# A change to a kernel

A Trainium2 kernel in raw Bass. Each change is traced through the code before it is run; then its result is given, and at the end why.

## The inputs

From the reference program:

~~~python
D_MODEL = 1024
BATCH = 1
SEQ = 256
DEPTH = 1
MEM_LEN = 256
EPS = 1e-6
LRU_WIDTH = 512
LRU_BLOCKS = 8
LRU_BLOCK = LRU_WIDTH // LRU_BLOCKS
CONV_WIDTH = 4
LRU_C = 8.0
MLA_HEADS = 8
QK_NOPE = 64
QK_ROPE = 32
QK_HEAD = QK_NOPE + QK_ROPE
V_DIM = 64
Q_LORA = 256
KV_LORA = 128
MLA_WIDTH = MLA_HEADS * V_DIM
ROPE_THETA = 10000.0
Q_BLOCK = 128
MIX_WIDTH = LRU_WIDTH + MLA_WIDTH
OFF_Y = LRU_WIDTH
OFF_CQ = 2 * LRU_WIDTH
OFF_CKV = OFF_CQ + Q_LORA
OFF_KR = OFF_CKV + KV_LORA
IN_COLS = OFF_KR + QK_ROPE
MEM_HEADS = 4
MEM_HEAD_DIM = 128
MEM_WIDTH = MEM_HEADS * MEM_HEAD_DIM
D_FF = 2816
FFN_CONV = 3
DEPTH_2 = 2
HEAD_DIM = 64
N_ATTN_HEADS = D_MODEL // HEAD_DIM
N_DIFF_HEADS = N_ATTN_HEADS // 4
DIL_GROUPS = ((128, 1), (512, 4), (2048, 16))
HEADS_PER_DIL = (N_ATTN_HEADS - N_DIFF_HEADS) // len(DIL_GROUPS)
N_DIL_HEADS = HEADS_PER_DIL * len(DIL_GROUPS)
DIL_WIDTH = N_DIL_HEADS * HEAD_DIM
DIFF_QK_DIM = HEAD_DIM // 2
DIFF_V_WIDTH = N_DIFF_HEADS * HEAD_DIM
def setup_inputs(seed=0):
    out = dict(first_inputs(seed))
    for name, value in second_inputs(seed + 1).items():
        if name != "x":
            out[name + "_2"] = value
    return out
def setup_inputs(seed=0):
    import zlib
    import numpy as np
    out = dict(_drawn_inputs(seed))
    spreads = {}
    factors = {'lru_b_a': 8.0,
     'lru_b_i': 8.0,
     'mem_attn_norm': 6.776,
     'mem_norm': 3.802,
     'mem_q_norm': 3.429,
     'mem_k_norm': 3.421,
     'ffn_conv_b': 3.707,
     'attn_norm_2': 2.848,
     'dil_q_gain_2': 8.0,
     'dil_k_gain_2': 8.0,
     'diff_q_gain_2': 8.0,
     'diff_k_gain_2': 5.434,
     'diff_lambda_q2_2': 6.539,
     'diff_lambda_k2_2': 2.824,
     'diff_out_gain_2': 24.886,
     'hgrn_norm_2': 33.785,
     'hgrn_out_gain_2': 109.476,
     'ffn_norm_2': 8.0,
     'moe_norm_2': 7.232}
    for name, (base, spread) in spreads.items():
        noise = np.random.default_rng([zlib.crc32(name.encode()), seed]).standard_normal(out[name].shape)
        drawn = base * np.exp(spread * noise) if base else spread * noise
        out[name] = __import__('jax').numpy.asarray(drawn.astype(out[name].dtype))
    for name, factor in factors.items():
        out[name] = (out[name] * factor).astype(out[name].dtype)
    return out
~~~

## The kernel

This version passes the check below. Parts that the changes do not touch are left out, as marked.

~~~python
import math
import numpy as np
import concourse.bass as bass
from concourse import mybir
F32 = mybir.dt.float32
I32 = mybir.dt.int32
U32 = mybir.dt.uint32
ALU = mybir.AluOpType
ACT = mybir.ActivationFunctionType
AX = mybir.AxisListType.X
P = 128
S = 256
WORK = 13312
TT = S // P
D = 1024
KD = D // P
EPS = 1e-6
HALF = 512
UNIT = 2048
RAW = 7
SPLIT = 3
LRU_W = 512
LC = LRU_W // P
Q_LORA, KV_LORA, ROPE = 256, 128, 32
HEADS, NOPE, QK, VD = 8, 64, 96, 64
TAIL = Q_LORA + KV_LORA + ROPE
D_FF = 2816
FT = D_FF // P
# ... lines 29 to 31 left out
HG_HEADS, CHUNK = 8, 64
NE, FE = 8, 3584
ECH = FE // HALF
# ... lines 35 to 38 left out
    at, out = 0, {}
# ... lines 40 to 58 left out
UNITS_AT, N_FIXED = offsets([("w_in", 4), ("w_in_tail", 2), ("w_mem_kv", 4), ("w_uq", 1), ("w_ukv", 1), ("w_out", 4),
# ... lines 60 to 63 left out
FIRST_RAW = N_FIXED % RAW
# ... lines 65 to 73 left out
NORMS = ["attn_norm", "mem_norm", "mem_attn_norm", "ffn_norm", "attn_norm_2", "ffn_norm_2", "hgrn_norm_2", "moe_norm_2"]
def build(nc, units_d, consts_d, cols_d, rows_d, moe_gain_d, lru_w_d, x_d, mem_d, pos_d, out_d):
    def sb(name, shape, dt=F32):
        return nc.alloc_sbuf_tensor(name, [P] + shape, dt)
    raw = sb("raw", [RAW, UNIT])
# ... lines 79 to 88 stand in the diff
    cols = sb("cols", [N_COLS])
    rows = sb("rows", [N_ROWS])
    pos = sb("pos", [TT], I32)
    small = sb("small", [416])
    work_at = nc.sbuf_base
    work = sb("work", [WORK])
    work_r = nc.alloc_sbuf_tensor_at("work_r", [P, WORK], F32R, offset=work_at)
    work_b = nc.alloc_sbuf_tensor_at("work_b", [P, 2 * WORK], mybir.dt.bfloat16, offset=work_at)
    ps = nc.alloc_psum_tensor("ps", [P, 8, HALF], F32)
# ... lines 98 to 102 left out
    def area(at, *shape, of=None):
        n = int(np.prod(shape))
        assert at + n <= WORK
        v = (work if of is None else of)[:, at:at + n]
        if len(shape) == 2:
            v = v.rearrange("p (a b) -> p a b", a=shape[0])
        if len(shape) == 3:
            v = v.rearrange("p (a b c) -> p a b c", a=shape[0], b=shape[1])
        return v
    def const(name, n, at=0):
        return consts[:, CONST[name] + at:CONST[name] + at + n]
    def col(name, c, n=1):
        return cols[:, COLS[name] + c:COLS[name] + c + n]
    def row(name, n):
        return rows[:, ROWS[name]:ROWS[name] + n]
    ident = const("ident", P)
# ... lines 119 to 137 left out
    def sem(name):
        shared = place.get(name, (name, 0))[0]
        if shared not in sems:
            sems[shared] = nc.alloc_semaphore(shared)
        return sems[shared]
    def reached(name, value):
        return sem(name), value + place.get(name, (name, 0))[1]
    def tile_of(name, i):
        return reached(name, 3 * (i // TT) + 2 + i % TT)
# ... lines 147 to 186 left out
    apT = [area(12544 + DIST_W * b, DIST_W) for b in range(2)]
    asq = [area(9216, 1024), area(9216, 1024), area(9216, 1024), area(1024, 1024)]
    dsq = area(9216, 512)
    S_BANKS, PT_BANK, O_BANK, QT_BANK = (3, 4), 5, 6, 7
# ... lines 191 to 201 stand in the diff
    xeh, xel = area(4096, KD, P, of=work_r), area(5120, KD, P, of=work_r)
    ehh = [area(8192 + 512 * b, 4, P, of=work_r) for b in range(2)]
    ehl = [area(9216 + 512 * b, 4, P, of=work_r) for b in range(2)]
    eh = [area(10240 + 512 * b, HALF) for b in range(2)]
    esg = area(11264, HALF)
# ... lines 207 to 210 left out
    Gw = junk[:, 0:256].rearrange("p (t s) -> p t s", t=TT)
    slot = const("slot", P)
    block_cm = nc.Block()
    block = block_cm.__enter__()
# ... lines 215 to 221 stand in the diff
    def rows_of(name):
        return area(0, TT, D) if name == "mem_attn_norm" else xn
    def attention_units(stage):
# ... lines 225 to 240 left out
    SCORE_BANK = (0, 1, 6)
    att = {}
    for s, at in ATT_AT.items():
# ... lines 244 to 265 left out
    heads_st = [sb(f"heads_st{i}", [64]) for i in range(3)]
# ... lines 267 to 269 left out
    lbs = {k: tiny(8) for k in ("d", "lb", "one_minus")}
    dec = tiny(32)
# ... lines 272 to 284 left out
    def counted(ins, name, by=1):
        counts[name] = counts.get(name, 0) + by
        ins.then_inc(sem(name), by)
    @block.tensor
    def _(pe):
        newest = [0]
        def unit(n):
            pe.wait_ge(sem("hi_made"), n + 1)
            newest[0] = n
            return wh[:, n % SPLIT, :], wl[:, n % SPLIT, :]
        def rest_made():
            pe.wait_ge(sem("lo_made"), newest[0] + 1)
        def release(n, name):
            released[n] = reached(name, counts[name])
        def split_product(out, terms, first=True, last=True, ready=None, weights="moving", rest=rest_made):
# ... lines 300 to 315 left out
        def by_k(w, k, n):
            return [p[:, 0:k * n].rearrange("p (k n) -> p k n", k=k) for p in w]
        def accumulate(out, pairs, first=True, last=True):
# ... lines 319 to 383 left out
        def feature_major(out, w, c):
            cs = slice(c * P, (c + 1) * P)
            return split_product(out, [(w[0][:, k, cs], w[1][:, k, cs], hTh[:, k, :], hTl[:, k, :]) for k in range(KD)],
                                 ready=tile_ready, weights="stationary")
        def token_major(name, n0, srch, srcl, banks, width=HALF):
# ... lines 389 to 400 left out
        def transposes(stage, blocks, banks, evacuated):
            for g in range(0, len(blocks), 4):
                b = banks[(g // 4) % len(banks)]
                if g // 4 >= len(banks):
                    pe.wait_ge(*reached(evacuated, g // 4 - len(banks) + 1))
                for j, src in enumerate(blocks[g:g + 4]):
                    w = src.shape[-1]
                    ins = nc.tensor.transpose(ps[0:w, b, j * P:(j + 1) * P], src, ident)
                counted(ins, stage)
# ... lines 410 to 571 left out
        def attn_out(n, q):
            w = by_k(unit(at_out + n), 2, D)
            t, h = q // 2, q % 2
            ts, hs = slice(t * P, (t + 1) * P), slice(h * HALF, (h + 1) * HALF)
# ... lines 576 to 686 left out
            attn_out(3, q)
        norm("ffn_norm_2")
        gated("ffn2", UNITS_AT["ffn_gate_up"])
# ... lines 690 to 756 stand in the diff
                                         for k in range(KD)], ready=tile_ready, rest=lambda: None).then_inc(sem("logits"), 1)
        pe.wait_ge(sem("logits_read"), 1)
        for t in range(TT):
            ins = nc.tensor.transpose(ps[:, 6, t * NE:(t + 1) * NE], logitsT[:, t * P:(t + 1) * P], ident[0:NE, 0:NE])
        ins.then_inc(sem("logits"), 1)
        pe.wait_ge(sem("selected"), 1)
        before = const("before", P)
# ... lines 764 to 768 left out
        pe.sem_inc(sem("unit_used"), 3)
# ... lines 770 to 782 left out
        def experts(first, last, again):
            with nc.tensor.Fori(first, last) as e:
# ... lines 785 to 792 left out
                for c in range(ECH + 1):
# ... lines 794 to 819 left out
                    if c > 0:
# ... lines 821 to 830 left out
                        for half in range(2):
                            w = unit_of(("down", d, half))
                            for h in range(2):
                                hs = slice(h * HALF, (h + 1) * HALF)
                                ins = split_product(ps[:, 4 + h, :],
                                                    [(ehh[d % 2][:, 2 * half + k, :], ehl[d % 2][:, 2 * half + k, :],
                                                      w[0][:, k, hs], w[1][:, k, hs]) for k in range(2)],
                                                    first=(d == 0 and half == 0), last=(d == ECH - 1 and half == 1),
# ... lines 839 to 842 left out
        def scatter():
            for i, b in enumerate(ADD_BANKS):
                t, hs = i // 2, slice((i % 2) * HALF, (i % 2 + 1) * HALF)
# ... lines 846 to 877 left out
        head = RAW + FIRST_RAW
# ... lines 879 to 914 left out
    def _(act):
        A = nc.scalar.activation
        made = [0]
        def hi_to(m):
            for n in range(made[0], m):
                act.wait_ge(raw_loaded[n % RAW], 16 * (n // RAW + 1))
                if n >= SPLIT:
                    act.wait_ge(*released[n - SPLIT])
                A(wh[:, n % SPLIT, :], raw[:, n % RAW, :], ACT.Copy).then_inc(sem("hi_made"), 1)
            made[0] = max(made[0], m)
# ... lines 925 to 972 left out
        def oT_high(stage, groups, gain=1.0):
            for g in range(groups):
                act.wait_ge(*reached(stage + "_oT_ps", g + 1))
                A(hTh[:, 2 * g:2 * g + 2, :], ps[:, g, :].rearrange("p (a b) -> p a b", a=2), ACT.Identity,
                  scale=gain).then_inc(sem(stage + "_oT_hi"), 1)
# ... lines 978 to 1001 left out
        A(z, z, ACT.Sigmoid, scale=2.0 * math.sqrt(2.0 / math.pi)).then_inc(sem("gelu_sig"), 1)
# ... lines 1003 to 1128 left out
        at = UNITS_AT["attn_w_in"]
# ... lines 1130 to 1140 left out
        def attn_turned(j, i):
            act.wait_ge(*reached("attn_qkT_ps", 2 * j + i + 1))
            gain = (("dil_q_gain_2", "dil_k_gain_2"), ("diff_q_gain_2", "diff_k_gain_2"))[j == 0][i]
            A((aqT, akT)[i][j], ps[:, QT_BANK, :].rearrange("p (a b) -> p a b", a=2), ACT.Identity,
              scale=col(gain, 0)).then_inc(sem("attn_qkT"), 1)
# ... lines 1146 to 1248 left out
        for f in range(FT + 1):
            if f < FT:
                act.wait_ge(*reached("ffn2_gu", f + 1))
                A(sg[f % 4], ps[:, f % 4, 0:S], ACT.Sigmoid).then_inc(sem("ffn2_gated_sigmoid"), 1)
                hi_to(UNITS_AT["ffn_gate_up"] + f + 4)
            if f >= 1:
                j = f - 1
                act.wait_ge(*reached("ffn2_gated_read", j + 1))
                A(hidh[:, j, :], sg[j % 4], ACT.Copy).then_inc(sem("ffn2_hid_hi"), 1)
        hi_to(UNITS_AT["hgrn_w_in"] + 2)
        A(rh[:], col("moe_w_router_2", 0, KD * NE), ACT.Copy).then_inc(sem("router_hi"), 1)
        norm("hgrn_norm_2", UNITS_AT["hgrn_w_in"] + 3)
# ... lines 1261 to 1271 stand in the diff
                A(gD[:], gB[:, 4 * half:4 * half + 4, :], ACT.Exp).then_inc(sem("hgrn_eq"), 1)
                A(dec[:, 16 * half:16 * half + 16],
                  gB[:, 4 * half:4 * half + 4, :].rearrange("p h (c j) -> p (h c) j", j=CHUNK)[:, :, CHUNK - 1],
                  ACT.Exp).then_inc(sem("hgrn_dec"), 1)
# ... lines 1276 to 1326 stand in the diff
            act.wait_ge(sem("tokens_left"), i + 1)
            A(parts[i][:], tokens[:], ACT.Copy).then_inc(sem("tokens_part"), 1)
        def tokens_high(q, e):
            act.wait_ge(sem("bank7_full"), e * 3 + q + 1)
            A(xeh[:, 4 * q:4 * q + 4, :], ps[:, TOKEN_BANKS[q], :].rearrange("p (a b) -> p a b", a=4), ACT.Copy).then_inc(sem("tokens_hi"), 1)
        def experts(first, last):
            with nc.scalar.Fori(first, last) as e:
                def hi(j):
# ... lines 1335 to 1337 left out
                    A(wh[:, n % SPLIT, :], raw[:, n % RAW, :], ACT.Copy).then_inc(sem("hi_made"), 1)
                def hidden_high(c):
                    act.wait_ge(sem("hidden_transposed"), e * ECH + c + 1)
                    A(ehh[c % 2][:], ps[:, 6, :].rearrange("p (a b) -> p a b", a=4), ACT.Copy).then_inc(sem("hidden_hi"), 1)
# ... lines 1342 to 1382 left out
    def _(dve):
        V = nc.vector
        steps = [0]
        def step(ins):
            ins.then_inc(sem("vector_step"), 1)
            steps[0] += 1
            dve.wait_ge(*reached("vector_step", steps[0]))
# ... lines 1390 to 1392 left out
        def lo_to(m):
            for n in range(made[0], m):
                dve.wait_ge(sem("hi_made"), n + 1)
                V.tensor_tensor(wl[:, n % SPLIT, :], raw[:, n % RAW, :], wh[:, n % SPLIT, :].bitcast(F32),
                                ALU.subtract).then_inc(sem("lo_made"), 1)
            made[0] = max(made[0], m)
        def oT_low(stage, groups, gain=1.0):
            for g in range(groups):
                dve.wait_ge(*reached(stage + "_oT_hi", g + 1))
                V.scalar_tensor_tensor(out=hTl[:, 2 * g:2 * g + 2, :], in0=ps[:, g, :].rearrange("p (a b) -> p a b", a=2),
                                       scalar=gain, in1=hTh[:, 2 * g:2 * g + 2, :].bitcast(F32), op0=ALU.mult,
                                       op1=ALU.subtract).then_inc(sem(stage + "_oT"), 1)
        def norm_rows(name):
            i = NORM_OF[name]
            src = mem if name == "mem_norm" else x
# ... lines 1408 to 1432 left out
        def residual(stage, n, following, bank=4):
            lo_to(following + 1)
            for t in range(TT):
                for h in range(2):
                    dve.wait_ge(*reached(stage, n - 3 + 2 * t + h))
                    xs = x[:, t, h * HALF:(h + 1) * HALF]
                    V.tensor_tensor(xs, ps[:, bank + 2 * t + h, :], xs, ALU.add).then_inc(sem("x_ready"), 1)
# ... lines 1440 to 1508 left out
        step(V.scalar_tensor_tensor(out=sp["p"], in0=sp["p"], scalar=1.0, in1=sp["s"], op0=ALU.add, op1=ALU.mult))
        step(V.tensor_scalar(sp["c"], sp["c"], 0.0, -8.0, ALU.max, ALU.mult))
        V.scalar_tensor_tensor(out=sp["out"], in0=sp["p"], scalar=-16.0, in1=sp["c"], op0=ALU.mult,
                               op1=ALU.add).then_inc(sem("softplus"), 1)
# ... lines 1513 to 1560 left out
        ins = V.reciprocal(ri[1][:, 2, :], ri[1][:, 0, :])
# ... lines 1562 to 1625 left out
        for i, (m, sq, scale) in enumerate(((mq, msq, QK ** -0.5), (mk, msk, 1.0))):
# ... lines 1627 to 1703 left out
        at = UNITS_AT["attn_w_in"]
# ... lines 1705 to 1748 left out
        def out_copied(j):
            _, _, cs = value_of(j)
            dve.wait_ge(*reached("dil_att_weighted", j + 1))
            if j < DIFF_HEADS:
                for t in range(TT):
                    ins = V.tensor_scalar(xn[:, t, cs], ps[:, O_BANK, 64 * t:64 * t + 64], dinv[:, 4 * j + t:4 * j + t + 1],
                                          None, ALU.mult)
            else:
                ins = V.tensor_copy(xn[:, :, cs], ps[:, O_BANK, 0:P].rearrange("p (t c) -> p t c", t=TT))
            ins.then_inc(sem("dil_att_out"), 1)
# ... lines 1759 to 1897 left out
        residual("ffn2_x_change", 14, UNITS_AT["hgrn_w_in"])
        norm_rows("hgrn_norm_2")
        dve.wait_ge(sem("router_hi"), 1)
        V.tensor_tensor(rl[:], col("moe_w_router_2", 0, KD * NE), rh[:].bitcast(F32), ALU.subtract).then_inc(sem("router_lo"), 1)
        V.tensor_tensor(lbs["d"], col("hgrn_lb_logits_2", 8, 8), col("hgrn_lb_logits_2", 0, 8),
# ... lines 1903 to 1928 stand in the diff
        def factors(half, step_):
            hs = slice(4 * half, 4 * half + 4)
            b16 = chunks(gB[:, hs, :])
            if step_ == 0:
                if half == 1:
                    dve.wait_ge(*reached("hgrn_factors", 4))
                V.tensor_tensor(chunks(gD[:]), b16, b16[:, :, CHUNK // 2:CHUNK // 2 + 1].to_broadcast([P, 16, CHUNK]),
                                ALU.subtract).then_inc(sem("hgrn_d1"), 1)
            if step_ == 1:
                dve.wait_ge(*reached("hgrn_eq", 4 * half + 1))
                V.tensor_tensor(gQ[:], gQ[:], gq[:, hs, :], ALU.mult).then_inc(sem("hgrn_factors"), 1)
                dve.wait_ge(*reached("hgrn_eq", 4 * half + 2))
                V.tensor_tensor(gK[:], gK[:], gk[:, hs, :], ALU.mult).then_inc(sem("hgrn_factors"), 1)
                dve.wait_ge(*reached("hgrn_factors", 4 * half + 2))
                dve.wait_ge(*reached("hgrn_eq", 4 * half + 3))
                V.tensor_tensor(gq[:, hs, :], gq[:, hs, :], gD[:], ALU.mult).then_inc(sem("hgrn_factors"), 1)
            if step_ == 2:
                dve.wait_ge(*reached("hgrn_factors", 4 * half + 3))
                V.tensor_tensor(chunks(gD[:]), b16[:, :, CHUNK - 1:CHUNK].to_broadcast([P, 16, CHUNK]), b16,
                                ALU.subtract).then_inc(sem("hgrn_d2"), 1)
            if step_ == 3:
                dve.wait_ge(*reached("hgrn_eq", 4 * half + 4))
                V.tensor_tensor(gk[:, hs, :], gk[:, hs, :], gD[:], ALU.mult).then_inc(sem("hgrn_factors"), 1)
        def out_norm(half, step_):
# ... lines 1953 to 1955 left out
            if step_ == 0:
                sq = gB[:, 4 * half:4 * half + 4, :].rearrange("p a b -> p (a b)").rearrange("p (t h v) -> p t h v", t=TT, v=P)
                dve.wait_ge(*reached("hgrn_o_copied", 2 * (half + 1)))
                step(V.tensor_tensor(sq, heads, heads, ALU.mult))
                step(V.tensor_reduce(st[0], sq.rearrange("p t h v -> p (t h) v"), AX, ALU.add))
                V.tensor_scalar(st[0], st[0], 1.0 / P, EPS, ALU.mult, ALU.add).then_inc(sem("hgrn_ms"), 1)
            else:
                dve.wait_ge(*reached("hgrn_std", half + 1))
# ... lines 1964 to 2012 stand in the diff
        L, rank, s1, s2, tmp = (rt[:, i] for i in range(5))
        dve.wait_ge(sem("logits"), 2)
        step(V.tensor_copy(L, ps[:, 6, 0:TT * NE].rearrange("p (t e) -> p t e", t=TT)))
# ... lines 2016 to 2025 left out
        V.sem_inc(sem("selected"), 1)
# ... lines 2027 to 2032 left out
        step(V.scalar_tensor_tensor(out=tmp, in0=tmp, scalar=1.0, in1=sel, op0=ALU.add, op1=ALU.mult))
# ... lines 2034 to 2074 left out
        def experts(first, last, again):
            with nc.vector.Fori(first, last) as e:
                def lo(j):
# ... lines 2078 to 2110 left out
                for h in range(2):
                    hs = slice(h * HALF, (h + 1) * HALF)
# ... lines 2113 to 2159 left out
def lay_out(a):
# ... lines 2161 to 2167 left out
        elif name in ("mla_q_norm", "mla_k_norm"):
# ... lines 2169 to 2180 left out
    def by_columns(at, w):
        for j in range(w.shape[1] // S):
            put(at + j, k_tiles(w[:, j * S:(j + 1) * S]))
    def by_halves(at, w, width=HALF):
        for j in range(w.shape[1] // width):
            for half in range(2):
                put(at + 2 * j + half, k_tiles(w[half * HALF:(half + 1) * HALF, j * width:(j + 1) * width]))
# ... lines 2188 to 2190 left out
    U = UNITS_AT
# ... lines 2192 to 2201 left out
    for name, gate, up in (("w_up", w_up[:, :D_FF], w_up[:, D_FF:]),
                           ("ffn_gate_up", f["ffn_w_gate_2"][0], f["ffn_w_up_2"][0])):
        for j in range(FT):
            cut = slice(P * j, P * (j + 1))
# ... lines 2206 to 2208 left out
    for j in range(4):
        q0, k0, v0 = (256 * j - 256, 512 + 256 * j, 1280 + 256 * j) if j > 0 else (2304, 2560, 2816)
        qk = np.concatenate([w_attn[:, :, q0:q0 + 256], w_attn[:, :, k0:k0 + 256]], axis=2)
        for u in range(2):
            put(U["attn_w_in"] + 3 * j + u, np.concatenate([qk[k] for k in range(4 * u, 4 * u + 4)], axis=1))
# ... lines 2214 to 2222 stand in the diff
            w = f[f"moe_w_{what}_2"][0, e]
            if what == "down":
                w = w[c * HALF + half * S:c * HALF + (half + 1) * S]
            else:
                w = w[half * HALF:(half + 1) * HALF, c * HALF:(c + 1) * HALF]
# ... lines 2228 to 2235 left out
    def token_major(v):
        return np.ascontiguousarray(v.reshape(TT, P, -1).transpose(1, 0, 2))
# ... lines 2238 to 2253 left out
~~~

## The check

Each version is built for the chip and then run in the instruction-level simulator with its race detector on. The run must end, and the outputs must be finite and agree with the reference within bounds. A version can fail by a data race, a semaphore race, a deadlock, NaN or inf, wrong values, a read of memory that it has not written, or a refusal by the build. The simulator fills memory that was never written with NaN and refuses most reads of bytes that still belong to an earlier tile.

## Change 1, to the kernel above

~~~diff
--- before.py
+++ after.py
@@ -79,10 +79,8 @@
     wh = sb("wh", [SPLIT, UNIT], F32R)
     wl = sb("wl", [SPLIT, UNIT], F32R)
     x = sb("x", [TT, D])
-    hT_at = nc.sbuf_base
     hTh = sb("hTh", [KD, S], F32R)
     hTl = sb("hTl", [KD, S], F32R)
-    hP = nc.alloc_sbuf_tensor_at("hP", [P, KD, S], F32, offset=hT_at)
     xn = sb("xn", [TT, D])
     junk = sb("junk", [HALF])
     consts = sb("consts", [N_CONST])
@@ -191,11 +189,12 @@
     oTh = [area(0, 2, S, of=work_r)] + [hTh[:, 2 * g:2 * g + 2, :] for g in range(3)]
     oTl = [area(512, 2, S, of=work_r)] + [hTl[:, 2 * g:2 * g + 2, :] for g in range(3)]
     gq, gk, gB = area(0, HG_HEADS, S), area(2048, HG_HEADS, S), area(4096, HG_HEADS, S)
-    gv, gg = area(6144, TT, D), area(8192, TT, D)
+    gv = [area(6144 + 1024 * i, TT, HALF) for i in range(2)]
+    gg = [area(2048 * i, TT, HALF) for i in range(2)]
     gD, gQ, gK = area(10240, 4, S), area(11264, 4, S), area(12288, 4, S)
-    kstT = hP[:, 0:4, :]
-    AT = hP[:, 4:8, :].rearrange("p a b -> p (a b)").rearrange("p (h c) -> p h c", h=8)
-    state = junk[:, 0:512].rearrange("p (h v) -> p h v", h=4)
+    kstT, AT = area(8192, 4, S), area(9216, 4, P)
+    state = [junk[:, 0:512].rearrange("p (h v) -> p h v", h=4), area(9728, 4, P)]
+    goTh, goTl = area(4096, 4, S, of=work_r), area(6144, 4, S, of=work_r)
     moe_gain = area(4096, D)
     parts = [work_b[:, 2048 * i:2048 * (i + 1)].rearrange("p (t d) -> p t d", t=TT) for i in range(3)]
     tokens = area(6144, TT, D)
@@ -215,7 +214,7 @@
     ssq, msum, std, rstd = tiny(16), tiny(16), tiny(16), tiny(16)
     n_ssq = {}
     NORM_OF = {n: i for i, n in enumerate(NORMS)}
-    NORM_BANK = {n: 4 if n == "attn_norm_2" else 0 for n in NORMS}
+    NORM_BANK = {n: 4 if n in ("attn_norm_2", "hgrn_norm_2") else 0 for n in NORMS}
     X_AFTER = {"mixer": 4, "memory": 8, "ffn": 12, "attn2": 16, "ffn2": 20, "hgrn": 24}
     NORM_NEEDS = {"mem_attn_norm": 4, "ffn_norm": 8, "attn_norm_2": 12, "ffn_norm_2": 16, "hgrn_norm_2": 20,
                   "moe_norm_2": 24}
@@ -690,67 +689,174 @@
         project_out("ffn2_x_change", UNITS_AT["ffn_w_down"], FT, hidh, hidl,
                     lambda k: pe.wait_ge(*reached("ffn2_hid", k + 1)))
         norm("hgrn_norm_2")
-        for g in range(16):
-            if g % 2 == 0:
-                w = by_k(unit(UNITS_AT["hgrn_w_in"] + g // 2), KD, S)
-            if g >= 8:
-                pe.wait_ge(*reached("hgrn_q_read", g - 7))
-            counted(feature_major(ps[:, g % 8, 0:S], w, g % 2), "hgrn_in")
-            if g % 2 == 1:
-                release(UNITS_AT["hgrn_w_in"] + g // 2, "hgrn_in")
-        for j in range(4):
-            pe.wait_ge(*reached("hgrn_in_read", 2 * j + 2))
-            token_major("hgrn_in2", UNITS_AT["hgrn_w_in"] + 8 + 2 * j, hTh, hTl, (2 * j, 2 * j + 1))
-        for half in range(2):
-            pe.wait_ge(*reached("hgrn_in_read", 16))
-            pe.wait_ge(*reached("hgrn_factors", 4 * half + 3))
+        hg_in, hg_out = UNITS_AT["hgrn_w_in"], UNITS_AT["hgrn_w_out"]
+        def hg_feature(u, c, bank):
+            w = by_k(unit(hg_in + u), KD, S)
+            counted(feature_major(ps[:, bank, 0:S], w, c), "hgrn_in")
+            if c == 1:
+                release(hg_in + u, "hgrn_in")
+        def hg_token(u, half, t, bank):
+            w = by_k(unit(hg_in + u), KD // 2, HALF)
+            ts = slice(t * P, (t + 1) * P)
+            ins = split_product(ps[:, bank, :], [(hTh[:, 4 * half + k, ts], hTl[:, 4 * half + k, ts], w[0][:, k, :], w[1][:, k, :])
+                                                 for k in range(4)], first=(half == 0), last=(half == 1))
+            if half == 1 or t == 1:
+                name = "hgrn_in" if half == 1 else "hgrn_part"
+                counted(ins, name)
+            if t == 1:
+                release(hg_in + u, name)
+        def hg_scores(half, pair):
+            pe.wait_ge(*reached("hgrn_factors", 4 * half + 2))
             if half == 1:
-                pe.wait_ge(*reached("hgrn_state", 12))
+                pe.wait_ge(*reached("hgrn_state", 3))
+            for h in (2 * pair, 2 * pair + 1):
+                for c in range(4):
+                    q0, cs = 64 * (c % 2), slice(c * 64, c * 64 + 64)
+                    col0 = h * P + (c // 2) * 64
+                    ins = nc.tensor.matmul(ps[q0:q0 + 64, 4, col0:col0 + 64], gK[:, h, cs], gQ[:, h, cs], start=True, stop=True)
+            counted(ins, "hgrn_scores")
+        def hg_keysT(half, b):
+            pe.wait_ge(*reached("hgrn_factors", 4 * half + 4))
+            if b == 0 and half == 1:
+                pe.wait_ge(*reached("hgrn_state", 3))
+            if b == 1:
+                pe.wait_ge(*reached("hgrn_masked", half + 1))
+            for j in range(2):
+                for t in range(TT):
+                    ins = nc.tensor.transpose(ps[:, 5 - b, j * S + t * P:j * S + (t + 1) * P],
+                                              gk[:, 4 * half + 2 * b + j, t * P:(t + 1) * P], ident)
+            counted(ins, "hgrn_keysT")
+        def hg_kv(half, c):
+            q0, t = 64 * (c % 2), c // 2
+            pe.wait_ge(*reached("hgrn_keysT_copied", 2 * half + 2))
+            pe.wait_ge(*reached("hgrn_in_read", (6, 14)[half]))
+            if c == 2:
+                pe.wait_ge(*reached("hgrn_state", 3 * half + 1))
             for h in range(4):
-                for c in range(4):
-                    q0 = 64 * (c % 2)
-                    for m, lo in ((32, 0), (64, 32)):
-                        col0 = h * P + (c // 2) * 64 + lo
-                        ins = nc.tensor.matmul(ps[q0:q0 + m, 0, col0:col0 + 32], gK[:, h, c * 64:c * 64 + m],
-                                               gQ[:, h, c * 64 + lo:c * 64 + lo + 32], start=True, stop=True)
-            counted(ins, "hgrn_scores")
-            pe.wait_ge(*reached("hgrn_factors", 4 * half + 4))
+                ins = nc.tensor.matmul(ps[:, 5 - c % 2, h * P:(h + 1) * P], kstT[q0:q0 + 64, h, t * P:(t + 1) * P],
+                                       gv[half][q0:q0 + 64, t, h * P:(h + 1) * P], start=True, stop=True)
+            counted(ins, "hgrn_kv")
+        def hg_out_of(half, c):
+            q0, t = 64 * (c % 2), c // 2
+            pe.wait_ge(*reached("hgrn_masked", half + 1))
+            if c == 0 and half == 1:
+                pe.wait_ge(*reached("hgrn_oT", 2))
+            if c > 0:
+                pe.wait_ge(*reached("hgrn_factors", 4 * half + 3))
+                pe.wait_ge(*reached("hgrn_state", 3 * half + c))
             for h in range(4):
+                o = ps[q0:q0 + 64, 6 + h // 2, (h % 2) * S + t * P:(h % 2) * S + (t + 1) * P]
+                ins = nc.tensor.matmul(o, AT[q0:q0 + 64, h, t * 64:(t + 1) * 64], gv[half][q0:q0 + 64, t, h * P:(h + 1) * P],
+                                       start=True, stop=(c == 0))
+                if c > 0:
+                    ins = nc.tensor.matmul(o, gq[:, 4 * half + h, c * 64:(c + 1) * 64], state[(c - 1) % 2][:, h, :], start=False,
+                                           stop=True)
+            counted(ins, "hgrn_o")
+        def hg_oT(half, b):
+            pe.wait_ge(*reached("hgrn_gated", half + 1))
+            if half == 1:
+                pe.wait_ge(*reached("hgrn_state", 6))
+            for j in range(2):
                 for t in range(TT):
-                    ins = nc.tensor.transpose(ps[:, 1 + h // 2, (h % 2) * S + t * P:(h % 2) * S + (t + 1) * P],
-                                              gk[:, 4 * half + h, t * P:(t + 1) * P], ident)
-            counted(ins, "hgrn_keysT")
-            pe.wait_ge(*reached("hgrn_keysT_copied", 2 * (half + 1)))
-            pe.wait_ge(*reached("hgrn_masked", half + 1))
-            if half == 1:
-                pe.wait_ge(*reached("hgrn_o_copied", 2))
-            for c in range(4):
-                q0, t = 64 * (c % 2), c // 2
-                for h in range(4):
-                    head = 4 * half + h
-                    v = gv[q0:q0 + 64, t, head * P:(head + 1) * P]
-                    o = ps[q0:q0 + 64, 4 + h // 2, (h % 2) * S + t * P:(h % 2) * S + (t + 1) * P]
-                    ins = nc.tensor.matmul(o, AT[q0:q0 + 64, head, t * 64:(t + 1) * 64], v, start=True, stop=(c == 0))
-                    if c > 0:
-                        pe.wait_ge(*reached("hgrn_state", 12 * half + 4 * (c - 1) + h + 1))
-                        ins = nc.tensor.matmul(o, gq[:, head, c * 64:(c + 1) * 64], state[:, h, :], start=False,
-                                               stop=True)
-                    counted(ins, "hgrn_o")
-                if c < 3:
-                    for h in range(4):
-                        head = 4 * half + h
-                        if c > 0 or half > 0:
-                            pe.wait_ge(*reached("hgrn_state", 12 * half + 4 * c + h - 3))
-                        counted(nc.tensor.matmul(ps[:, (3, 6, 7, 0)[h], 0:P], kstT[q0:q0 + 64, h, t * P:(t + 1) * P],
-                                                 gv[q0:q0 + 64, t, head * P:(head + 1) * P], start=True, stop=True),
-                                "hgrn_kv")
-        pe.wait_ge(*reached("hgrn_o_copied", 4))
-        for half in range(2):
-            pe.wait_ge(*reached("hgrn_gated", half + 1))
-            transposes("hgrn_oT_ps", [xn[:, t, c * P:(c + 1) * P] for c in range(4 * half, 4 * half + 4) for t in range(TT)],
-                       range(2 * half, 2 * half + 2), "")
-        pe.wait_ge(*reached("hgrn_oT", 4))
-        project_out("hgrn_x_change", UNITS_AT["hgrn_w_out"], KD, hTh, hTl, lambda k: None)
+                    c = 4 * half + 2 * b + j
+                    ins = nc.tensor.transpose(ps[:, (6, 4)[half] + b, j * S + t * P:j * S + (t + 1) * P],
+                                              xn[:, t, c * P:(c + 1) * P], ident)
+            counted(ins, "hgrn_oT_ps")
+        def hg_project(n, q):
+            w = by_k(unit(hg_out + n), 2, D)
+            t, h = q // 2, q % 2
+            ts, hs = slice(t * P, (t + 1) * P), slice(h * HALF, (h + 1) * HALF)
+            oh, ol = (goTh, goTl) if n < 2 else (hTh[:, 4:8, :], hTl[:, 4:8, :])
+            if n == 0:
+                pe.wait_ge(*reached("hgrn_in_read", 13 + q))
+            pe.wait_ge(*reached("hgrn_oT", n + 1))
+            r = 2 * (n % 2)
+            ins = split_product(ps[:, q, :], [(oh[:, r + k, ts], ol[:, r + k, ts], w[0][:, k, hs], w[1][:, k, hs])
+                                              for k in range(2)], first=(n == 0), last=(n == 3))
+            if n == 3 or q == 3:
+                counted(ins, "hgrn_x_change")
+            if q == 3:
+                release(hg_out + n, "hgrn_x_change")
+        for g in range(4):
+            hg_feature(g // 2, g % 2, g)
+        for g in range(4):
+            pe.wait_ge(*reached("hgrn_in_read", g + 1))
+            hg_feature(2 + g // 2, g % 2, g)
+        pe.wait_ge(*reached("hgrn_q_read", 1))
+        hg_token(4, 0, 0, 0)
+        pe.wait_ge(*reached("hgrn_q_read", 2))
+        hg_token(4, 0, 1, 1)
+        hg_token(5, 1, 0, 0)
+        hg_token(5, 1, 1, 1)
+        pe.wait_ge(*reached("hgrn_q_read", 3))
+        hg_feature(6, 0, 2)
+        pe.wait_ge(*reached("hgrn_q_read", 4))
+        hg_feature(6, 1, 3)
+        hg_scores(0, 0)
+        pe.wait_ge(*reached("hgrn_in_read", 5))
+        hg_feature(7, 0, 0)
+        hg_scores(0, 1)
+        pe.wait_ge(*reached("hgrn_in_read", 6))
+        hg_feature(7, 1, 1)
+        hg_keysT(0, 0)
+        hg_keysT(0, 1)
+        pe.wait_ge(*reached("hgrn_in_read", 7))
+        hg_feature(8, 0, 2)
+        hg_kv(0, 0)
+        hg_out_of(0, 0)
+        pe.wait_ge(*reached("hgrn_in_read", 8))
+        hg_feature(8, 1, 3)
+        hg_kv(0, 1)
+        pe.wait_ge(*reached("hgrn_in_read", 9))
+        hg_feature(9, 0, 0)
+        hg_out_of(0, 1)
+        hg_kv(0, 2)
+        pe.wait_ge(*reached("hgrn_in_read", 10))
+        hg_feature(9, 1, 1)
+        hg_out_of(0, 2)
+        pe.wait_ge(*reached("hgrn_q_read", 5))
+        hg_token(10, 0, 0, 2)
+        hg_out_of(0, 3)
+        pe.wait_ge(*reached("hgrn_q_read", 6))
+        hg_token(10, 0, 1, 3)
+        hg_token(11, 1, 0, 2)
+        hg_token(11, 1, 1, 3)
+        pe.wait_ge(*reached("hgrn_q_read", 7))
+        hg_token(12, 0, 0, 0)
+        pe.wait_ge(*reached("hgrn_q_read", 8))
+        hg_token(12, 0, 1, 1)
+        hg_scores(1, 0)
+        hg_token(13, 1, 0, 0)
+        hg_scores(1, 1)
+        hg_oT(0, 0)
+        hg_token(13, 1, 1, 1)
+        hg_oT(0, 1)
+        pe.wait_ge(*reached("hgrn_in_read", 11))
+        hg_token(14, 0, 0, 2)
+        hg_keysT(1, 0)
+        hg_keysT(1, 1)
+        pe.wait_ge(*reached("hgrn_in_read", 12))
+        hg_token(14, 0, 1, 3)
+        hg_kv(1, 0)
+        hg_token(15, 1, 0, 2)
+        hg_out_of(1, 0)
+        hg_kv(1, 1)
+        hg_token(15, 1, 1, 3)
+        hg_out_of(1, 1)
+        hg_kv(1, 2)
+        hg_project(0, 0)
+        hg_out_of(1, 2)
+        hg_project(0, 1)
+        hg_out_of(1, 3)
+        hg_project(0, 2)
+        hg_project(0, 3)
+        for q in range(4):
+            hg_project(1, q)
+        hg_oT(1, 0)
+        hg_oT(1, 1)
+        for n in (2, 3):
+            for q in range(4):
+                hg_project(n, q)
         norm("moe_norm_2")
         pe.wait_ge(sem("router_lo"), 1)
         split_product(ps[0:NE, 7, 0:S], [(rh[:, k * NE:(k + 1) * NE], rl[:, k * NE:(k + 1) * NE], hTh[:, k, :], hTl[:, k, :])
@@ -1261,11 +1367,32 @@
         act.wait_ge(*reached("lb_diff", 1))
         A(lbs["lb"], lbs["d"], ACT.Sigmoid)
         A(lbs["one_minus"], lbs["d"], ACT.Sigmoid, scale=-1.0).then_inc(sem("lb"), 1)
+        at = UNITS_AT["hgrn_w_in"]
+        def forget_gate(i):
+            act.wait_ge(*reached("hgrn_in", i + 1 if i < 4 else i + 7))
+            b = i if i < 4 else (i - 2) % 4
+            A(gB[:, i, :], ps[:, b, 0:S], ACT.Sigmoid)
+            A(gk[:, i, :], ps[:, b, 0:S], ACT.Sigmoid, scale=-1.0).then_inc(sem("hgrn_in_read"), 1)
+        def query_gate(i):
+            act.wait_ge(*reached("hgrn_in", i + 5 if i < 4 else i + 11))
+            b = i if i < 4 else (i - 2) % 4
+            A(gq[:, i, :], ps[:, b, 0:S], ACT.Sigmoid).then_inc(sem("hgrn_q_sigmoid"), 1)
+        def values(half, t):
+            act.wait_ge(*reached("hgrn_in", (9, 21)[half] + t))
+            A(gv[half][:, t, :], ps[:, t, :], ACT.Copy).then_inc(sem("hgrn_in_read"), 1)
+        def out_gate(half, t):
+            act.wait_ge(*reached("hgrn_in", (19, 23)[half] + t))
+            act.wait_ge(*reached("hgrn_o", 4))
+            A(gg[half][:, t, :], ps[:, 2 + t, :], ACT.Sigmoid).then_inc(sem("hgrn_in_read"), 1)
+        def log_forget(half):
+            act.wait_ge(*reached("hgrn_forget", half + 1))
+            b = gB[:, 4 * half:4 * half + 4, :]
+            A(b, b, ACT.Ln).then_inc(sem("hgrn_logf"), 1)
         def factors(half, step_):
             if step_ == 0:
                 act.wait_ge(*reached("hgrn_d1", half + 1))
                 if half == 1:
-                    act.wait_ge(*reached("hgrn_scores", 1))
+                    act.wait_ge(*reached("hgrn_scores", 2))
                 A(gQ[:], gD[:], ACT.Exp).then_inc(sem("hgrn_eq"), 1)
                 A(gK[:], gD[:], ACT.Exp, scale=-1.0).then_inc(sem("hgrn_eq"), 1)
                 act.wait_ge(*reached("hgrn_eq", 4 * half + 2))
@@ -1276,51 +1403,87 @@
             else:
                 act.wait_ge(*reached("hgrn_d2", half + 1))
                 A(gD[:], gD[:], ACT.Exp).then_inc(sem("hgrn_eq"), 1)
-        for g in range(24):
-            if g >= 16 and g % 2 == 0:
-                hi_to(UNITS_AT["hgrn_w_in"] + g - 8 + 4)
-            if g == 20:
-                act.wait_ge(*reached("hgrn_forget", 1))
-                A(gB[:], gB[:], ACT.Ln).then_inc(sem("hgrn_logf"), 1)
-            if g in (21, 22):
-                factors(0, g - 21)
-            act.wait_ge(*(reached("hgrn_in", g + 1) if g < 16 else tile_of("hgrn_in2", g - 16)))
-            if g < 8:
-                A(gq[:, g, :], ps[:, g % 8, 0:S], ACT.Sigmoid).then_inc(sem("hgrn_q_sigmoid"), 1)
-            elif g < 16:
-                A(gB[:, g - 8, :], ps[:, g % 8, 0:S], ACT.Sigmoid)
-                A(gk[:, g - 8, :], ps[:, g % 8, 0:S], ACT.Sigmoid, scale=-1.0).then_inc(sem("hgrn_in_read"), 1)
-            elif g < 20:
-                A(gg[:, g % 2, ((g - 16) // 2) * HALF:((g - 16) // 2 + 1) * HALF], ps[:, g % 8, :],
-                  ACT.Sigmoid).then_inc(sem("hgrn_in_read"), 1)
-            else:
-                A(gv[:, g % 2, ((g - 20) // 2) * HALF:((g - 20) // 2 + 1) * HALF], ps[:, g % 8, :],
-                  ACT.Copy).then_inc(sem("hgrn_in_read"), 1)
-            if g % 2 == 1:
-                hi_to(UNITS_AT["hgrn_w_in"] + (g // 2 if g < 16 else g - 8) + 4)
-        for half in range(2):
-            act.wait_ge(*reached("hgrn_keysT", half + 1))
+        def keys_turned(half, b):
+            act.wait_ge(*reached("hgrn_keysT", 2 * half + b + 1))
             if half == 1:
-                act.wait_ge(*reached("hgrn_kv", 12))
+                act.wait_ge(*reached("hgrn_kv", 3))
+            A(kstT[:, 2 * b:2 * b + 2, :], ps[:, 5 - b, :].rearrange("p (a c) -> p a c", a=2),
+              ACT.Copy).then_inc(sem("hgrn_keysT_copied"), 1)
+        def out_copied(half):
+            act.wait_ge(*reached("hgrn_o", 4 * (half + 1)))
             for b in range(2):
-                A(kstT[:, 2 * b:2 * b + 2, :], ps[:, 1 + b, :].rearrange("p (a c) -> p a c", a=2),
-                  ACT.Copy).then_inc(sem("hgrn_keysT_copied"), 1)
-            if half == 0:
-                factors(1, 0)
-                factors(1, 1)
-            else:
-                act.wait_ge(*reached("hgrn_ms", 1))
-                A(heads_st[1][:, 0:8], heads_st[0][:, 0:8], ACT.Sqrt).then_inc(sem("hgrn_std"), 1)
-            for b in range(2):
-                act.wait_ge(*reached("hgrn_o", 16 * (half + 1)))
                 for t in range(TT):
                     dst = xn[:, t, (4 * half + 2 * b) * P:(4 * half + 2 * b + 2) * P].rearrange("p (a v) -> p a v", a=2)
-                    src = ps[:, 4 + b, :].rearrange("p (a t v) -> p t a v", a=2, t=TT)[:, t]
+                    src = ps[:, 6 + b, :].rearrange("p (a t v) -> p t a v", a=2, t=TT)[:, t]
                     ins = A(dst, src, ACT.Copy)
                 ins.then_inc(sem("hgrn_o_copied"), 1)
-        act.wait_ge(*reached("hgrn_ms", 2))
-        A(heads_st[1][:, 8:16], heads_st[0][:, 8:16], ACT.Sqrt).then_inc(sem("hgrn_std"), 1)
-        oT_high("hgrn", 4, col("hgrn_out_gain_2", 0))
+        def out_std(half):
+            act.wait_ge(*reached("hgrn_ms", half + 1))
+            A(heads_st[1][:, 8 * half:8 * half + 8], heads_st[0][:, 8 * half:8 * half + 8], ACT.Sqrt).then_inc(sem("hgrn_std"), 1)
+        def out_turned(half, b):
+            act.wait_ge(*reached("hgrn_oT_ps", 2 * half + b + 1))
+            dst = goTh[:, 2 * b:2 * b + 2, :] if half == 0 else hTh[:, 4 + 2 * b:6 + 2 * b, :]
+            A(dst, ps[:, (6, 4)[half] + b, :].rearrange("p (a b) -> p a b", a=2), ACT.Identity,
+              scale=col("hgrn_out_gain_2", 0)).then_inc(sem("hgrn_oT_hi"), 1)
+        forget_gate(0)
+        forget_gate(1)
+        hi_to(at + 4)
+        forget_gate(2)
+        forget_gate(3)
+        hi_to(at + 5)
+        query_gate(0)
+        query_gate(1)
+        hi_to(at + 6)
+        query_gate(2)
+        query_gate(3)
+        log_forget(0)
+        hi_to(at + 7)
+        factors(0, 0)
+        hi_to(at + 8)
+        values(0, 0)
+        factors(0, 1)
+        values(0, 1)
+        hi_to(at + 9)
+        forget_gate(4)
+        forget_gate(5)
+        hi_to(at + 10)
+        forget_gate(6)
+        forget_gate(7)
+        keys_turned(0, 0)
+        keys_turned(0, 1)
+        hi_to(at + 11)
+        query_gate(4)
+        query_gate(5)
+        hi_to(at + 12)
+        query_gate(6)
+        query_gate(7)
+        log_forget(1)
+        hi_to(at + 13)
+        factors(1, 0)
+        out_copied(0)
+        hi_to(at + 14)
+        factors(1, 1)
+        out_std(0)
+        out_gate(0, 0)
+        out_gate(0, 1)
+        hi_to(at + 15)
+        hi_to(at + 16)
+        values(1, 0)
+        out_turned(0, 0)
+        values(1, 1)
+        out_turned(0, 1)
+        hi_to(at + 17)
+        keys_turned(1, 0)
+        keys_turned(1, 1)
+        hi_to(at + 18)
+        out_gate(1, 0)
+        out_gate(1, 1)
+        hi_to(at + 19)
+        out_copied(1)
+        out_std(1)
+        hi_to(at + 20)
+        out_turned(1, 0)
+        out_turned(1, 1)
         hi_to(N_FIXED + 2)
         norm("moe_norm_2", N_FIXED + SPLIT)
         for i in range(2):
@@ -1903,26 +2066,22 @@
                         ALU.subtract).then_inc(sem("lb_diff"), 1)
         lo_to(UNITS_AT["hgrn_w_in"] + 2)
         norm_low("hgrn_norm_2", UNITS_AT["hgrn_w_in"] + 3)
-        for g in range(8):
-            dve.wait_ge(*reached("hgrn_q_sigmoid", g + 1))
-            V.tensor_tensor(gq[:, g, :], gq[:, g, :], ps[:, g, 0:S], ALU.mult).then_inc(sem("hgrn_q_read"), 1)
-            if g % 2 == 1:
-                lo_to(UNITS_AT["hgrn_w_in"] + g // 2 + 4)
-        dve.wait_ge(*reached("lb", 1))
-        for g in range(8):
-            dve.wait_ge(*reached("hgrn_in_read", g + 1))
-            V.tensor_scalar(gB[:, g, :], gB[:, g, :], lbs["one_minus"][:, g:g + 1], lbs["lb"][:, g:g + 1], ALU.mult, ALU.add)
-            ins = V.tensor_scalar(gk[:, g, :], gk[:, g, :], lbs["one_minus"][:, g:g + 1], None, ALU.mult)
-            if g % 2 == 1:
-                lo_to(UNITS_AT["hgrn_w_in"] + 4 + g // 2 + 4)
-        step(ins)
-        V.sem_inc(sem("hgrn_forget"), 1)
         at = UNITS_AT["hgrn_w_in"]
-        lo_to(at + 16)
-        dve.wait_ge(*reached("hgrn_logf", 1))
-        for h in range(HG_HEADS):
-            ins = V.tensor_tensor_scan(gB[:, h, :], const("reset", S), gB[:, h, :], 0.0, ALU.mult, ALU.add)
-        step(ins)
+        def query(i):
+            dve.wait_ge(*reached("hgrn_q_sigmoid", i + 1))
+            b = i if i < 4 else (i - 2) % 4
+            V.tensor_tensor(gq[:, i, :], gq[:, i, :], ps[:, b, 0:S], ALU.mult).then_inc(sem("hgrn_q_read"), 1)
+        def forget(i):
+            dve.wait_ge(*reached("hgrn_in_read", i + 1 if i < 4 else i + 3))
+            V.tensor_scalar(gB[:, i, :], gB[:, i, :], lbs["one_minus"][:, i:i + 1], lbs["lb"][:, i:i + 1], ALU.mult, ALU.add)
+            ins = V.tensor_scalar(gk[:, i, :], gk[:, i, :], lbs["one_minus"][:, i:i + 1], None, ALU.mult)
+            if i % 4 == 3:
+                ins.then_inc(sem("hgrn_forget"), 1)
+        def cumulated(half):
+            dve.wait_ge(*reached("hgrn_logf", half + 1))
+            for h in range(4 * half, 4 * half + 4):
+                ins = V.tensor_tensor_scan(gB[:, h, :], const("reset", S), gB[:, h, :], 0.0, ALU.mult, ALU.add)
+            step(ins)
         def chunks(v):
             return v.rearrange("p h (c j) -> p (h c) j", j=CHUNK)
         causal = const("chunk_causal", P).bitcast(U32)
@@ -1964,49 +2123,103 @@
                 step(V.reciprocal(st[2], st[1]))
                 r_ = st[2].rearrange("p (t h) -> p t h", t=TT).unsqueeze(3).to_broadcast([P, TT, 4, P])
                 step(V.tensor_tensor(heads, heads, r_, ALU.mult))
-                V.tensor_tensor(o, o, gg[:, :, half * HALF:(half + 1) * HALF], ALU.mult).then_inc(sem("hgrn_gated"), 1)
+                dve.wait_ge(*reached("hgrn_in_read", (12, 16)[half]))
+                V.tensor_tensor(o, o, gg[half], ALU.mult).then_inc(sem("hgrn_gated"), 1)
+        def masked(half):
+            dve.wait_ge(*reached("hgrn_scores", 2 * half + 2))
+            if half == 1:
+                dve.wait_ge(*reached("hgrn_o", 4))
+            for h in range(4):
+                ins = V.copy_predicated(AT[:, h, :], causal, ps[:, 4, h * P:(h + 1) * P])
+            ins.then_inc(sem("hgrn_masked"), 1)
+        def next_state(half, c):
+            dve.wait_ge(*reached("hgrn_kv", 3 * half + c + 1))
+            dve.wait_ge(*reached("hgrn_dec", half + 1))
+            if c == 0 and half == 1:
+                dve.wait_ge(*reached("hgrn_o", 4))
+            if c > 0:
+                dve.wait_ge(*reached("hgrn_state", 3 * half + c))
+            if c == 2:
+                dve.wait_ge(*reached("hgrn_o", 4 * half + 2))
+            for h in range(4):
+                kv = ps[:, 5 - c % 2, h * P:(h + 1) * P]
+                if c == 0:
+                    ins = V.tensor_copy(state[0][:, h, :], kv)
+                else:
+                    k = 16 * half + 4 * h + c
+                    ins = V.scalar_tensor_tensor(out=state[c % 2][:, h, :], in0=state[(c - 1) % 2][:, h, :], scalar=dec[:, k:k + 1],
+                                                 in1=kv, op0=ALU.mult, op1=ALU.add)
+            ins.then_inc(sem("hgrn_state"), 1)
+        def out_rest(half, b):
+            i = 2 * half + b
+            dve.wait_ge(*reached("hgrn_oT_hi", i + 1))
+            hi = goTh[:, 2 * b:2 * b + 2, :] if half == 0 else hTh[:, 4 + 2 * b:6 + 2 * b, :]
+            lo = goTl[:, 2 * b:2 * b + 2, :] if half == 0 else hTl[:, 4 + 2 * b:6 + 2 * b, :]
+            V.scalar_tensor_tensor(out=lo, in0=ps[:, (6, 4)[half] + b, :].rearrange("p (a b) -> p a b", a=2),
+                                   scalar=col("hgrn_out_gain_2", 0), in1=hi.bitcast(F32), op0=ALU.mult,
+                                   op1=ALU.subtract).then_inc(sem("hgrn_oT"), 1)
+        dve.wait_ge(*reached("lb", 1))
+        forget(0)
+        forget(1)
+        lo_to(at + 4)
+        step(V.memset(AT[:], 0.0))
+        forget(2)
+        forget(3)
+        lo_to(at + 5)
+        query(0)
+        query(1)
+        lo_to(at + 6)
+        query(2)
+        query(3)
+        lo_to(at + 7)
+        cumulated(0)
         factors(0, 0)
         factors(0, 1)
         factors(0, 2)
+        lo_to(at + 8)
+        factors(0, 3)
+        lo_to(at + 9)
+        forget(4)
+        forget(5)
+        lo_to(at + 10)
+        masked(0)
+        forget(6)
+        forget(7)
+        lo_to(at + 11)
+        next_state(0, 0)
+        query(4)
+        next_state(0, 1)
+        query(5)
+        lo_to(at + 12)
+        next_state(0, 2)
+        query(6)
+        query(7)
+        lo_to(at + 13)
+        cumulated(1)
+        factors(1, 0)
+        factors(1, 1)
+        factors(1, 2)
+        out_norm(0, 0)
+        lo_to(at + 14)
+        factors(1, 3)
+        lo_to(at + 15)
+        out_norm(0, 1)
+        lo_to(at + 16)
+        masked(1)
+        out_rest(0, 0)
+        out_rest(0, 1)
+        lo_to(at + 17)
+        next_state(1, 0)
         lo_to(at + 18)
-        factors(0, 3)
-        lo_to(UNITS_AT["hgrn_w_out"] + 3)
-        dve.wait_ge(*reached("hgrn_in_read", 16))
-        step(V.memset(AT[:], 0.0))
-        for half in range(2):
-            dve.wait_ge(*reached("hgrn_scores", half + 1))
-            for h in range(4):
-                ins = V.copy_predicated(AT[:, 4 * half + h, :], causal, ps[:, 0, h * P:(h + 1) * P])
-            ins.then_inc(sem("hgrn_masked"), 1)
-            dve.wait_ge(*reached("hgrn_dec", half + 1))
-            if half == 0:
-                factors(1, 0)
-            else:
-                out_norm(0, 0)
-            for c in range(3):
-                for h in range(4):
-                    dve.wait_ge(*reached("hgrn_kv", 12 * half + 4 * c + h + 1))
-                    kv = ps[:, (3, 6, 7, 0)[h], 0:P]
-                    if c == 0:
-                        if half == 1:
-                            dve.wait_ge(*reached("hgrn_o", 16))
-                        V.tensor_copy(state[:, h, :], kv).then_inc(sem("hgrn_state"), 1)
-                    else:
-                        dve.wait_ge(*reached("hgrn_o", 16 * half + 4 * c + h + 1))
-                        dve.wait_ge(*reached("hgrn_state", 12 * half + 4 * (c - 1) + h + 1))
-                        V.scalar_tensor_tensor(out=state[:, h, :], in0=state[:, h, :], scalar=dec[:, 16 * half + 4 * h + c:16 * half + 4 * h + c + 1],
-                                               in1=kv, op0=ALU.mult, op1=ALU.add).then_inc(sem("hgrn_state"), 1)
-                if half == 0 and c == 0:
-                    factors(1, 1)
-                elif half == 0 and c == 1:
-                    factors(1, 2)
-                    factors(1, 3)
-                elif half == 1 and c == 0:
-                    out_norm(0, 1)
+        next_state(1, 1)
+        next_state(1, 2)
+        lo_to(at + 19)
         out_norm(1, 0)
         out_norm(1, 1)
-        oT_low("hgrn", 4, col("hgrn_out_gain_2", 0))
-        residual("hgrn_x_change", 7, N_FIXED)
+        lo_to(at + 20)
+        out_rest(1, 0)
+        out_rest(1, 1)
+        residual("hgrn_x_change", 7, N_FIXED, 0)
         norm("moe_norm_2", N_FIXED + SPLIT - 1)
         dve.wait_ge(sem("logits"), 1)
         V.tensor_copy(logitsT, ps[0:NE, 7, 0:S]).then_inc(sem("logits_read"), 1)
@@ -2214,9 +2427,15 @@
         put(U["attn_w_in"] + 3 * j + 2, np.concatenate([w_attn[k, :, v0:v0 + 256] for k in range(KD)], axis=1))
     by_rows(U["attn_w_out"], np.roll(f["attn_w_out_2"][0], S, axis=0))
     by_rows(U["ffn_w_down"], f["ffn_w_down_2"][0])
-    by_columns(U["hgrn_w_in"], f["hgrn_w_in_2"][0][:, 0:2 * D])
-    by_halves(U["hgrn_w_in"] + 8, f["hgrn_w_in_2"][0][:, 3 * D:])
-    by_halves(U["hgrn_w_in"] + 12, f["hgrn_w_in_2"][0][:, 2 * D:3 * D])
+    w_hg = f["hgrn_w_in_2"][0]
+    for half in range(2):
+        cut = slice(half * HALF, (half + 1) * HALF)
+        wq, wf, wv, wg = [w_hg[:, D * i:D * (i + 1)][:, cut] for i in range(4)]
+        u = U["hgrn_w_in"]
+        by_columns(u + (0, 6)[half], wf)
+        by_columns(u + (2, 8)[half], wq)
+        by_halves(u + (4, 12)[half], wv)
+        by_halves(u + (10, 14)[half], wg)
     by_rows(U["hgrn_w_out"], f["hgrn_w_out_2"][0])
     for e in range(NE):
         for j, (what, c, half) in enumerate(EXPERT_ORDER):
~~~

### Trace

**Step 1. Hunks in order.**
- Buffers: `hP` goes. `gv`, `gg` become per-half pairs, `state` becomes a pair, and `kstT`, `AT`, `goTh`, `goTl` move.
- `NORM_BANK` of `hgrn_norm_2` becomes 4.
- PE: the HGRN stage is rewritten as an interleaved schedule on banks 0-3 (projections, output), 4/5 (scores, keys, kv) and 6/7 (outputs), with a new semaphore `hgrn_part`.
- ACT: gates, values, copies and `hi_to` calls are reordered, and the counts of `hgrn_in_read`, `hgrn_keysT` and `hgrn_o` change.
- DVE: `query`, `forget`, `masked`, `next_state` and `out_rest` are reordered; the residual reads bank 0.
- Host: `hgrn_w_in` units are permuted.

**Step 2. Layout in `work` (words).** gq 0-2048, gk 2048-4096, gB 4096-6144, gv 6144-8192, kstT 8192-9216, AT 9216-9728, state[1] 9728-10240, gD/gQ/gK 10240-13312. The end equals `WORK`. The deliberate overlays are gg[0] on gq heads 0-3, gg[1] on gk heads 0-3, goTh on gB heads 0-3, and goTl on gv[0].

**Step 3. Do the overlays destroy live data?** `out_gate` waits `hgrn_o` 4, after `hg_out_of(0, 3)`, the last reader of gq heads 0-3; the keys transposes of half 0 precede it on PE, and the Trainium skill's TensorE page says MATMULs complete in program order. goTh is written after `hgrn_oT_ps` 1, which needs `hgrn_gated` 1, so gB's use as `sq` in `out_norm(0, 0)` is over. The half-1 `sq` is 5120-6144, clear of goTh. goTl follows those same events, beyond the last gv[0] read. hTh[4:8] is overwritten after `hgrn_oT_ps` 3, issued after `hg_token(15, 1, 1, 3)`. These overlays are ordered.

**Step 4. Projection counts.** PE increments `hgrn_in`: f0-3 give 1-4, q0-3 give 5-8, unit 5 gives 9, 10, units 6/7 give 11-14, units 8/9 give 15-18, unit 11 gives 19, 20, unit 13 gives 21, 22, unit 15 gives 23, 24. Units 4, 10, 12, 14 raise `hgrn_part` to 1-4. ACT waits `i + 7` for forget 4-7 (11-14), `i + 11` for query 4-7 (15-18), `(9,21)[half] + t` and `(19,23)[half] + t`. All agree. Bank `(i - 2) % 4` gives 2, 3, 0, 1, as PE wrote.

**Step 5. Reuse of banks 0-3.** `hgrn_in_read` runs forget 1-4, values 5-6, forget 7-10, gates 11-12, values 13-14, gates 15-16. PE waits 5/6 before unit 7 in banks 0/1, 7-10 before units 8/9, and `hgrn_q_read` 5/6 before unit 10 in banks 2/3, 7/8 before unit 12 in banks 0/1, then 11/12 before unit 14. `hg_project(0, q)` waits 13+q: banks 0, 1 last read by values, banks 2, 3 by gates. Each wait names the bank's last reader. The DVE read in `query` comes after ACT's, through `hgrn_q_sigmoid`.

**Step 6. Banks 4-7.** Scores use bank 4, and `masked` reads it. Key block 0 goes to bank 5 and block 1 to bank 4 after `hgrn_masked`. kv c=0,1,2 use banks 5, 4, 5; c=2 waits `hgrn_state` 3*half+1, the read of bank 5. Half-1 scores and keys wait state 3, which covers bank 4's read at state 2. `hg_oT(0)` in 6/7 follows `hgrn_gated` 1, hence `hgrn_o_copied` 2. `hg_out_of(1, 0)` waits `hgrn_oT` 2. `hg_oT(1)` in 4/5 waits state 6. In 6/7 each start/add pair finishes before the next start in that bank, so no open group loses its bits. No collision appears.

**Step 7. State and AT.** `state[0]` is rewritten at c=2 after `hgrn_o` 4*half+2 (the reader at c=1), and at half 1 c=0 after `hgrn_o` 4. `state[1]` at (1,1) comes after that too. AT is zeroed under `step`, and half 1's `masked` waits `hgrn_o` 4. The mask is the same for both halves, so unselected cells stay 0. kstT's second fill waits `hgrn_kv` 3.

**Step 8. DVE reading its own results.** The vector page warns that the DRAIN does not make a same-engine read-after-write safe. gk from `forget` is read in `factors` after `hgrn_logf`, itself after `hgrn_forget`, placed on the last gk write. gq from `query` is followed by `cumulated`'s `step`. `next_state` waits `hgrn_state` for c>0. These close.

**Step 9. Deadlock over three weight slots.** `hi_to` of unit n waits for release of n-3. Early trip: u3 needs u0 (`hgrn_in` 2); forget gates 0, 1 precede it on ACT, and PE reaches it unaided. Middle: u7 needs `hgrn_part` 1; PE needs `hgrn_q_read` 2, and DVE supplies that before `cumulated(0)`. DVE then waits at u7; ACT's `factors(0, 0)` needs only `hgrn_d1`, already issued. At u11, DVE needs `hgrn_in` 16: PE's `in_read` 8 is available. `next_state(0, 2)` then needs o 2 and kv 3; both are earlier on PE than its wait for state 3.

**Step 10. Later trips.** u13 needs `hgrn_part` 2, via `q_read` 6. `hg_oT(0, 0)` waits gated 1; DVE must pass u14, which needs `hgrn_in` 20, already issued. ACT `values(1, 0)` needs 21, before `hg_oT(0, 0)`; `values(1, 1)` needs 22, after it. ACT's `out_turned(0, 0)` between them needs only `hgrn_oT_ps` 1. u16 needs 22, u17 part 4, u18 in 24, u19 `hgrn_x_change` 1. DVE passes u17 before `next_state(1, 1)`, and part 4 precedes `kv(1, 0)`. `out_norm(1, 1)` precedes u19, which PE's `hg_project(0, 3)` frees. No cycle.

**Step 11. Output count.** `hgrn_x_change` goes 1, 2, 3 then 4-7 for n=3. `residual("hgrn_x_change", 7, N_FIXED, 0)` waits 4-7 and reads bank 2t+h = q. `hi_to(N_FIXED + 2)` needs releases 2 and 3. Consistent.

**Step 12. Weights.** Halves of f, q, v, g go to units 0/2/4/10 and 6/8/12/14, two units each, matching PE. `wq, wf, wv, wg` keep the former column order 0, D, 2D, 3D. Rows of `hgrn_w_out` units 0-1 are heads 0-3, matching goTh.

**Step 13. Full score blocks.** The old code skipped queries 0-31 against keys 32-63. Now those products, exponent up to 63 steps of log forget, are formed. Could they overflow? Possibly, if `lb` is tiny; its values are not printed. `copy_predicated` with `causal` selects only kept cells, so such a value would stay in PSUM and not enter AT.

**Step 14. Unseen lines.** The load of `moe_gain` into 4096-5120 now faces goTh, which PE reads until `hg_project(1, 3)`; its wait is left out. `place`'s offsets are left out too. Neither is guessed at.

**Step 15. Weighing.** No printed line fails. The riskiest new access is goTh/goTl over gB/gv[0], closed inside the stage by `pe.wait_ge(*reached("hgrn_gated", half + 1))` and the `hgrn_oT_ps` and `hgrn_oT_hi` waits. What remains is the unseen `moe_gain` load (a race) and overflow. The forecast is a pass.

Verdict before the run: it passes the check (chance of passing: 75 in 100).

### Result

The version produced NaN or inf.

~~~text
NonfiniteError: ps has 14 nonfinite elements, 0.08544921875%
~~~

## Trying a fix

Step 13 found the overflow but held it harmless. The message gives 14 of 16384 elements, the size of one `ps[:, 4, h * P:(h + 1) * P]` read in `masked`: the check rejects nonfinite operands before `causal` discards them. The late-key, early-query products must be skipped again.

~~~diff
--- before.py
+++ after.py
@@ -712,7 +712,9 @@
             for h in (2 * pair, 2 * pair + 1):
                 for c in range(4):
-                    q0, cs = 64 * (c % 2), slice(c * 64, c * 64 + 64)
-                    col0 = h * P + (c // 2) * 64
-                    ins = nc.tensor.matmul(ps[q0:q0 + 64, 4, col0:col0 + 64], gK[:, h, cs], gQ[:, h, cs], start=True, stop=True)
+                    q0 = 64 * (c % 2)
+                    for m, lo in ((32, 0), (64, 32)):
+                        col0 = h * P + (c // 2) * 64 + lo
+                        ins = nc.tensor.matmul(ps[q0:q0 + m, 4, col0:col0 + 32], gK[:, h, c * 64:c * 64 + m],
+                                               gQ[:, h, c * 64 + lo:c * 64 + lo + 32], start=True, stop=True)
             counted(ins, "hgrn_scores")
         def hg_keysT(half, b):
~~~

The overflowing quarter is no longer formed, and every kept causal product still is. The skipped cells hold older bank 4 data: in half 0 likely norm transposes, in half 1 the finite kv of c=1. `causal` rejects them. `hgrn_scores` still rises once per pair. What remains is a fault the early stop hid, chiefly the unseen `moe_gain` load over goTh or the offsets in `place`. A pass is likelier than not. Chance of passing: 77 in 100.

The patched version passed the check.

The run confirms that dropping the early-query, late-key block removes the failure; the patched version was not run on a chip. This cures the fault, since those products are no longer formed. It gives up the single matmul per head and chunk, which becomes two, and adds no waits. Narrowing `masked` to the kept blocks would leave the overflow in PSUM. The forecast's `moe_gain` worry is a guess at left-out lines.

## Why change 1 failed

The rule that decides the case comes from the message: the check wants the values that `copy_predicated` reads to be finite, even those that its mask discards. The earlier loop `for m, lo in ((32, 0), (64, 32))` protected these lines, since it never multiplied queries 0-31 by keys 32-63. By the code, AT is zeroed and takes only `causal` cells, so a chip would likely be unharmed.

The trace in hindsight. Step 13 reached the place and closed it wrongly. It asked about overflow, then ended with "such a value would stay in PSUM and not enter AT". That assumed that only outputs are tested for finiteness, although the check lists "NaN or inf" as a failure apart from "wrong values".

The printed code gave more. `factors` subtracts `b16` at `CHUNK // 2`, so gQ carries exp(D) and gK exp(-D), and neither exponent spans more than 32 steps of log forget. Their product for the first query and the last key spans 63, and fp32 overflows near exp(88.7), about 1.4 per step. The inputs scale `hgrn_norm_2` by 33.785, which points to strongly driven gates; the exact overflow still depends on the drawn data.

Step 15's "No printed line fails" is false: the printed matmul in `hg_scores` forms the values that `masked` then reads. The step listed overflow as a remainder and still forecast a pass. The recounted semaphore values and weight-slot waits in steps 4 to 11 hold, and the patched version passed with them unchanged. Step 1 says that `goTh` and `goTl` move; the diff adds them as new areas.

To carry over. When an edit merges split score blocks whose factors are exponentials centred mid-chunk, bound the exponent of the newly formed acausal products. A later mask does not excuse a nonfinite value that the check sees in PSUM.
